# A change to a kernel

A Trainium2 kernel in Tile for eight cores. Each change is traced through the code before it is run; then its result is given, and at the end why.

## The inputs

From the reference program:

~~~python
D_MODEL = 1024
BATCH = 1
SEQ = 512
DEPTH = 1
HEAD_DIM = 64
N_ATT_HEADS = (D_MODEL // 2) // HEAD_DIM
N_RWKV_HEADS = (D_MODEL // 2) // HEAD_DIM
ATT_W = N_ATT_HEADS * HEAD_DIM
RWKV_W = N_RWKV_HEADS * HEAD_DIM
MIX_W = ATT_W + RWKV_W
GRID_W = 64
WIN_H = 8
WIN_W = 16
ROWS_PER_BLOCK = 2
D_DECAY_LORA = 64
D_AAA_LORA = 64
D_GATE_LORA = 128
N_DIR = 2
SHIFT_W = 3 * RWKV_W + N_DIR * D_DECAY_LORA + N_DIR * D_AAA_LORA + D_GATE_LORA
IN_PROJ_W = 3 * ATT_W + SHIFT_W
N_EXPERTS = 32
TOP_K = 4
D_EXPERT = D_MODEL
SWIGLU_ALPHA = 1.702
SWIGLU_LIMIT = 7.0
EXPERT_BLOCK = 128
RMS_EPS = 1e-5
GN_EPS = 64e-5
kernel_name = "hybrid_na2d_birwkv7_moe_block"
_drawn_inputs = setup_float32
def setup_float32(seed: int = 0) -> dict:
    key = jax.random.key(0)
    ks = jax.random.split(key, 32)
    L, D, C = DEPTH, D_MODEL, RWKV_W
    nrm = lambda k, s, sc: jax.random.normal(k, s, jnp.float32) * sc
    return {
        "x": nrm(ks[0], (BATCH, SEQ, D), 1.0),
        "norm1_w": 1.0 + nrm(ks[1], (L, D), 0.05),
        "w_in": nrm(ks[2], (L, D, IN_PROJ_W), D ** -0.5),
        "attn_rpb": nrm(ks[3], (L, N_ATT_HEADS, 2 * WIN_H - 1, 2 * WIN_W - 1), 0.1),
        "attn_norm_w": 1.0 + nrm(ks[4], (L, ATT_W), 0.05),
        "rwkv_mu_prev": jax.random.uniform(ks[5], (L, SHIFT_W), jnp.float32, 0.0, 0.5),
        "rwkv_mu_next": jax.random.uniform(ks[6], (L, SHIFT_W), jnp.float32, 0.0, 0.5),
        "rwkv_w0": nrm(ks[7], (L, N_DIR, C), 0.5),
        "rwkv_w2": nrm(ks[8], (L, N_DIR, D_DECAY_LORA, C), 0.1),
        "rwkv_a0": nrm(ks[9], (L, N_DIR, C), 0.5),
        "rwkv_a2": nrm(ks[10], (L, N_DIR, D_AAA_LORA, C), 0.1),
        "rwkv_g2": nrm(ks[11], (L, D_GATE_LORA, C), D_GATE_LORA ** -0.5),
        "rwkv_k_k": 0.85 + nrm(ks[12], (L, C), 0.05),
        "rwkv_k_a": 1.0 + nrm(ks[13], (L, C), 0.05),
        "rwkv_r_k": nrm(ks[14], (L, N_RWKV_HEADS, HEAD_DIM), 0.1),
        "rwkv_ln_w": 1.0 + nrm(ks[15], (L, C), 0.05),
        "rwkv_ln_b": nrm(ks[16], (L, C), 0.01),
        "w_o": nrm(ks[17], (L, MIX_W, D), MIX_W ** -0.5),
        "norm2_w": 1.0 + nrm(ks[18], (L, D), 0.05),
        "router_w": nrm(ks[19], (L, D, N_EXPERTS), D ** -0.5),
        "router_b": nrm(ks[20], (L, N_EXPERTS), 0.01),
        "expert_w_up": nrm(ks[21], (L, N_EXPERTS, D, 2 * D_EXPERT), D ** -0.5),
        "expert_b_up": nrm(ks[22], (L, N_EXPERTS, 2 * D_EXPERT), 0.01),
        "expert_w_down": nrm(ks[23], (L, N_EXPERTS, D_EXPERT, D), D_EXPERT ** -0.5),
        "expert_b_down": nrm(ks[24], (L, N_EXPERTS, D), 0.01),
        "final_norm_w": 1.0 + nrm(ks[25], (D,), 0.05),
    }
def setup_float32(seed=0):
    import zlib
    import numpy as np
    out = dict(_drawn_inputs(seed))
    spreads = {}
    factors = {'rwkv_ln_b': 7.773, 'expert_b_up': 8.0, 'expert_b_down': 8.0}
    for name, (base, spread) in spreads.items():
        noise = np.random.default_rng([zlib.crc32(name.encode()), seed]).standard_normal(out[name].shape)
        drawn = base * np.exp(spread * noise) if base else spread * noise
        out[name] = __import__('jax').numpy.asarray(drawn.astype(out[name].dtype))
    for name, factor in factors.items():
        out[name] = (out[name] * factor).astype(out[name].dtype)
    return out
def setup_inputs():
    return {k: jnp.asarray(v).astype(jnp.bfloat16) for k, v in setup_float32(0).items()}
~~~

## The kernel

This version passes the check below. Parts that the changes do not touch are left out, as marked.

~~~python
import math
import numpy as np
import concourse.bass as bass
from concourse import mybir
from concourse.kernels.custom_comms.mesh import tile_mesh_einops_device
BF = mybir.dt.bfloat16
F16 = mybir.dt.float16
F32 = mybir.dt.float32
I32 = mybir.dt.int32
U32 = mybir.dt.uint32
ALU = mybir.AluOpType
AF = mybir.ActivationFunctionType
AX = mybir.AxisListType
RG = [list(range(8))]
ALL = ("core_a", "core_b", "hbm")
NEG = -30000.0
SLOTS = 128
def input_shard_spec():
    return {
        "attn_rpb": (None, ALL, None, None),
        "rwkv_w0": (None, None, ALL),
        "rwkv_w2": (None, None, None, ALL),
# ... lines 23 to 40 left out
    il = ((f <= p) & same(64)).astype(np.float32)
    iu = ((f >= p) & same(64)).astype(np.float32)
# ... lines 43 to 45 left out
    ident = np.eye(128, dtype=np.float32)
    colw = np.zeros((128, 64), np.float32)
# ... lines 48 to 74 left out
def kernel(tc, ins, outs):
    nc = tc.nc
    V, S, T, G = nc.vector, nc.scalar, nc.tensor, nc.gpsimd
# ... lines 78 to 81 left out
    bpad = nc.dram_tensor("rpb_pad", [16, 128], BF)
    flip = [0]
    def evac(o, i, scale=None, eng=None):
        e = eng
        if e is None:
            flip[0] ^= 1
            e = "v" if flip[0] else "s"
        if e == "v":
            if scale is None:
                return V.tensor_copy(o, i)
            return V.tensor_scalar(out=o, in0=i, scalar1=float(scale), scalar2=None, op0=ALU.mult)
        if scale is None:
            return S.copy(o, i)
        return S.activation(o, i, AF.Copy, scale=float(scale))
    wpool = tc.alloc_tile_pool(name="wts", bufs=25)
    keep = tc.alloc_tile_pool(name="keep", bufs=1)
    psum = tc.alloc_tile_pool(name="psum", bufs=5, space=bass.MemoryType.PSUM)
    psat = tc.alloc_tile_pool(name="psat", bufs=1, space=bass.MemoryType.PSUM)
    def ps(dt=F32, tag="bank"):
        return (psum if tag == "bank" else psat).tile([128, 512 if dt == F32 else 1024], dt, name=tag, tag=tag)
    cst = keep.tile([128, carr.shape[1]], F16, name="cst")
    ident = cst[:, 0:128]
    cc = lambda k: cst[:, coff[k][0]:coff[k][0] + coff[k][1]]
    bc4 = lambda a: a.unsqueeze(1).to_broadcast([128, 4, 128])
    ph1 = tc.alloc_tile_pool(name="ph1", bufs=1)
    SD = nc.sync.dma_start
    SD(out=cst[:, 0:128], in_=cdram[:, 0:128])
    xts = [wpool.tile([128, 2, 1024], BF, name="wp", tag="w") for _ in range(2)]
    for i in range(4):
        SD(out=xts[i // 2][:, i % 2, :], in_=xin[i * 128:(i + 1) * 128, :])
    rows0 = ph1.tile([8, 128], BF, name="rows0")
    SD(out=rows0[:], in_=ins["norm1_w"][0].rearrange("(a b) -> a b", a=8))
    GD = nc.gpsimd.dma_start
    rows = ph1.tile([15, 128], BF, name="rows")
    V.memset(rows[:], 0.0)
    w0row = ph1.tile([1, 128], BF, name="w0row")
    for nm, r0 in (("rwkv_mu_prev", 0), ("rwkv_mu_next", 5)):
# ... lines 119 to 121 left out
    for nm, r in (("rwkv_k_k", 12), ("rwkv_k_a", 13), ("rwkv_r_k", 14)):
# ... lines 123 to 125 left out
    W = ins["w_in"][0]
    wlo = [wpool.tile([128, 4, 384], BF, name="wlo", tag="w") for _ in range(2)]
    for q in range(2):
        SD(out=wlo[q][:], in_=W[q * 512:(q + 1) * 512, 3072:3456].rearrange("(kt p) c -> p kt c", p=128))
    for nm, r0 in (("rwkv_mu_prev", 0), ("rwkv_mu_next", 5)):
# ... lines 131 to 134 left out
    wrk = wpool.tile([128, 8, 128], BF, name="wrk", tag="w")
    wgrp = wpool.tile([128, 8, 4, 64], BF, name="wp", tag="w")
# ... lines 137 to 141 left out
    w2bd = ph1.tile([128, 128], BF, name="w2bd")
    a2bd = ph1.tile([128, 128], BF, name="a2bd")
# ... lines 144 to 149 left out
    g2 = ph1.tile([128, 64], BF, name="g2")
    SD(out=g2[:], in_=ins["rwkv_g2"][0])
    lnw = ph1.tile([128, 64], BF, name="lnw")
    lnb = ph1.tile([128, 64], BF, name="lnb")
# ... lines 154 to 156 left out
    for q in range(4):
        t = wpool.tile([128, 2, 1024], BF, name="wp", tag="w")
# ... lines 159 to 161 left out
    xm = keep.tile([128, 1024], BF, name="xm")
    SD(out=xm[64:128, :], in_=xin[bass.ds(pid_s * 64, 64), :])
    n2w = keep.tile([64, 1024], BF, name="n2w")
    SD(out=n2w[:], in_=ins["norm2_w"][:, :].to_broadcast([64, 1024]))
    rw = keep.tile([128, 8, 32], BF, name="rw")
    SD(out=rw[:], in_=ins["router_w"][0].rearrange("(kt p) e -> p kt e", p=128))
    rb = keep.tile([64, 32], BF, name="rb")
    SD(out=rb[:], in_=ins["router_b"][:, :].to_broadcast([64, 32]))
    bd = keep.tile([32, 1024], BF, name="bd")
    SD(out=bd[:], in_=ins["expert_b_down"][0])
    bu_r = keep.tile([64, 128], BF, name="bu_r")
    SD(out=bu_r[:], in_=ins["expert_b_up"][0].rearrange("e (t c) -> (e t) c", c=128))
    anr = keep.tile([8, 64], BF, name="anr")
    SD(out=anr[:], in_=ins["attn_norm_w"][0].rearrange("(r c) -> r c", r=8))
    idb = keep.tile([128, 128], BF, name="idb")
# ... lines 177 to 179 left out
    n1v = ph1.tile([128, 8], F32, name="n1v")
    V.tensor_copy(n1v[:], pv0[:, 0:8])
    rp = ph1.tile([16, 128], BF, name="rp")
    V.memset(rp[:], 0.0)
    g2b = ph1.tile([128, 16, 64], BF, name="g2b")
    V.memset(g2b[:], 0.0)
    def warm(n, lhs=None, w=128, rhs=None):
        t = ps(tag="tp")
        for _ in range(n):
            T.matmul(t[0:(lhs if lhs is not None else ident).shape[-1], 0:w], lhsT=ident if lhs is None else lhs,
                     rhs=ident if rhs is None else rhs, start=True, stop=True)
    warm(28)
    xnTs = [wpool.tile([128, 4, 512], F16, name="wp", tag="w") for _ in range(2)]
    ss = ph1.tile([128, 4], F32, name="ss")
    rs = ph1.tile([128, 4], F32, name="rs")
    half = keep.tile([128, 4], F32, name="half")
    V.memset(half[:], -0.5)
    xsl, ptl, pws = {}, {}, []
    def nA(i):
        junk = ph1.tile([128, 1024], BF, name="junk", tag="raw", bufs=4)
        S.activation(junk[:], xts[i // 2][:, i % 2, :], AF.Square, accum_out=ss[:, i:i + 1])
        V.tensor_scalar(out=rs[:, i:i + 1], in0=ss[:, i:i + 1], scalar1=1.0 / 1024, scalar2=1e-5, op0=ALU.mult, op1=ALU.add)
        pws.append(G.tensor_tensor(out=rs[:, i:i + 1], in0=rs[:, i:i + 1], in1=half[:, 0:1], op=ALU.pow))
    def nB(i):
        xsl[i] = ph1.tile([128, 1024], F16, name="xs", tag="raw", bufs=4)
        V.tensor_scalar(out=xsl[i][:], in0=xts[i // 2][:, i % 2, :], scalar1=rs[:, i:i + 1], scalar2=None, op0=ALU.mult)
        ptl[i] = ps(F16)
        for kt in range(8):
            T.transpose(ptl[i][:, kt * 128:(kt + 1) * 128], xsl[i][:, kt * 128:(kt + 1) * 128], ident)
    def nC(i):
        pt = ptl[i]
        tsl = slice(i * 128, (i + 1) * 128)
        V.tensor_tensor(out=xnTs[0][:, :, tsl], in0=pt[:, 0:512].rearrange("p (k t) -> p k t", k=4),
                        in1=n1v[:, 0:4].unsqueeze(2).to_broadcast([128, 4, 128]), op=ALU.mult)
        V.tensor_tensor(out=xnTs[1][:, 0, tsl], in0=pt[:, 512:640], in1=n1v[:, 4:5].to_broadcast([128, 128]), op=ALU.mult)
        for kt in range(5, 8):
            S.activation(xnTs[1][:, kt - 4, tsl], pt[:, kt * 128:(kt + 1) * 128], AF.Copy, scale=n1v[:, kt:kt + 1])
    with tc.manual_schedule(engines={mybir.EngineType.DVE, mybir.EngineType.Activation, mybir.EngineType.PE}):
        nA(0)
        nA(1)
# ... lines 220 to 229 left out
    pw = pws[-1]
    with tc.issue_after(pw.ins):
        G.dma_start(out=rp[0:15, 48:79], in_=ins["attn_rpb"][0, 0])
        G.dma_start(out=bpad[:, :], in_=rp[:])
        bt = bpad[:, :]
        def toep(row0, nrow):
            base = bt[row0:row0 + nrow, 0:64]
            return bass.AP(tensor=base.tensor, offset=base.offset, ap=[[1, 64], [128, nrow], [1, 64]])
        G.dma_start(out=g2b[0:64, 0:15, :], in_=toep(0, 15))
        G.dma_start(out=g2b[64:128, 1:16, :], in_=toep(0, 15))
    def padded(name):
        t = ph1.tile([128, 514], F16, name=name)
        V.memset(t[:, 0:1], 0.0)
        V.memset(t[:, 513:514], 0.0)
        return t
    def proj_half(pt, lhs, h):
        hs = slice(h * 256, h * 256 + 256)
        for kt in range(8):
            T.matmul(pt[:, hs], lhsT=lhs(kt), rhs=xnTs[kt // 4][:, kt % 4, hs], start=(kt == 0), stop=(kt == 7))
    def proj(lhs):
        pt = ps()
        for kt in range(8):
            T.matmul(pt[:], lhsT=lhs(kt), rhs=xnTs[kt // 4][:, kt % 4, :], start=(kt == 0), stop=(kt == 7))
        return pt
    def shift(t, g, rows_=slice(0, 128)):
        sp = ps()
        for j, o in enumerate((1, 0, 2)):
            T.matmul(sp[:], lhsT=diag[rows_, g, j, :], rhs=t[rows_, o:o + 512], start=(j == 0), stop=(j == 2))
        return sp
    E = ph1.tile
    l_dw = lambda kt: wlo[kt // 4][:, kt % 4, 0:128]
    l_da = lambda kt: wlo[kt // 4][:, kt % 4, 128:256]
    l_dg = lambda kt: wlo[kt // 4][:, kt % 4, 256:384]
    l_rk = lambda kt: wrk[:, kt, :]
    l_qv = lambda kt: wgrp[:, kt, 0:2, :].rearrange("p a c -> p (a c)")
    l_kv = lambda kt: wgrp[:, kt, 2:4, :].rearrange("p a c -> p (a c)")
    one_r = keep.tile([128, 128], BF, name="one_r")
    V.memset(one_r[:], 1.0)
# ... lines 268 to 270 left out
    diag = ph1.tile([128, 5, 3, 128], F16, name="diag")
    def mkdiag(g):
        for j, col in enumerate((c0[:, g:g + 1], vec(g), vec(5 + g))):
            V.tensor_scalar(out=diag[:, g, j, :], in0=cc("dup") if g == 0 else ident, scalar1=col, scalar2=None, op0=ALU.mult)
    with tc.manual_schedule(engines={mybir.EngineType.PE, mybir.EngineType.DVE, mybir.EngineType.Activation}):
        pv = ps(BF)
        T.transpose(pv[:, 0:15], rows[:], idb[0:15, 0:15])
        vecs = ph1.tile([128, 16], F32, name="vecs")
        V.tensor_copy(vecs[:, 0:15], pv[:, 0:15])
        vec = lambda r: vecs[:, r:r + 1]
        c0 = ph1.tile([128, 5], F32, name="c0")
        V.tensor_tensor(out=c0[:], in0=vecs[:, 0:5], in1=vecs[:, 5:10], op=ALU.add)
        V.tensor_scalar(out=c0[:], in0=c0[:], scalar1=-1.0, scalar2=1.0, op0=ALU.mult, op1=ALU.add)
        hvec = ph1.tile([128, 3], F32, name="hvec")
        V.tensor_scalar(out=hvec[:, 0:2], in0=vecs[:, 10:12], scalar1=0.5, scalar2=None, op0=ALU.mult)
        V.tensor_scalar(out=hvec[:, 2:3], in0=vec(13), scalar1=-1.0, scalar2=1.0, op0=ALU.mult, op1=ALU.add)
        KK, KA = 12, 13
        rk16 = ph1.tile([128, 1], F16, name="rk16")
        V.tensor_copy(rk16[:], vec(14))
        p_dw, p_rk = ps(), ps()
        proj_half(p_dw, l_dw, 0)
        proj_half(p_rk, l_rk, 0)
        proj_half(p_dw, l_dw, 1)
        t_dw = padded("pdw")
        V.tensor_copy(t_dw[:, 1:513], p_dw[:])
        mkdiag(2)
        proj_half(p_rk, l_rk, 1)
        prk_t = padded("prk_t")
        S.copy(prk_t[:, 1:513], p_rk[:])
        dwp = shift(t_dw, 2)
        mkdiag(0)
        tdw = E([128, 512], F16, name="tdw", tag="q1")
        S.activation(tdw[:], dwp[:], AF.Tanh)
        p_da = ps()
        proj_half(p_da, l_da, 0)
        wps = ps()
        for i in range(4):
            ts = slice(i * 128, (i + 1) * 128)
            T.matmul(wps[:, ts], lhsT=tdw[:, ts], rhs=w2bd[:], start=True, stop=False)
            T.matmul(wps[:, ts], lhsT=one_r[0:1, :], rhs=w0row[:], start=False, stop=True)
        tw = E([128, 4, 128], F16, name="tw")
        S.activation(tw[:].rearrange("p a c -> p (a c)"), wps[:], AF.Tanh, scale=0.5)
        kp = shift(prk_t, 0, slice(64, 128))
        lwt = E([128, 4, 128], F16, name="lwt")
        V.tensor_scalar(out=lwt[:], in0=tw[:], scalar1=al, scalar2=al, op0=ALU.mult, op1=ALU.add)
        kk0 = E([128, 512], F16, name="kk0", tag="q6")
        S.activation(kk0[:], kp[:], AF.Copy, scale=vec(KK))
        sq = E([64, 512], BF, name="sq")
        V.tensor_tensor(out=sq[:], in0=kk0[0:64, :], in1=kk0[0:64, :], op=ALU.mult)
        proj_half(p_da, l_da, 1)
        t_da = padded("pda")
        V.tensor_copy(t_da[:, 1:513], p_da[:])
        ssp = ps()
        for i in range(4):
            T.matmul(ssp[:, i:i + 1], lhsT=sq[:, i * 128:(i + 1) * 128], rhs=one_r[0:64, 0:1], start=True, stop=True)
        rnt = E([128, 4], F32, name="rnt")
        V.tensor_scalar(out=rnt[:], in0=ssp[:, 0:4], scalar1=1e-24, scalar2=None, op0=ALU.max)
        rpow = G.tensor_tensor(out=rnt[:], in0=rnt[:], in1=half[:], op=ALU.pow)
        cums, cprs = ps(), ps()
        for o, mk_ in ((cums, ("iu", "il")), (cprs, ("su", "sl"))):
            for z in range(2):
                zs = slice(z * 64, z * 64 + 64)
                for i in range(4):
                    T.matmul(o[zs, i * 128:(i + 1) * 128], lhsT=lwt[:, i, zs], rhs=cc(mk_[z]), start=True, stop=True)
        mkdiag(3)
        dap = shift(t_da, 3)
        e1 = E([128, 512], F32, name="e1", tag="e1")
        e2 = E([128, 512], F32, name="e2", tag="e2")
        e3 = E([128, 512], F32, name="e3")
        S.activation(e3[:], cums[:], AF.Exp, scale=-1.0)
        S.activation(e2[:], cprs[:], AF.Exp)
        da = E([128, 512], F16, name="da", tag="q2")
        V.tensor_copy(da[:], dap[:])
        araw = ps()
        T.matmul(araw[:], lhsT=a2bd[:], rhs=da[:], start=True, stop=True)
        dr = E([128, 4, 128], F32, name="dr", tag="raw", bufs=4)
        for i in range(4):
            V.tensor_scalar(out=dr[:, i, :], in0=ident, scalar1=rnt[:, i:i + 1], scalar2=None, op0=ALU.mult)
        ta = E([128, 512], F16, name="ta", tag="q3")
        S.activation(ta[:], araw[:], AF.Tanh, bias=hvec[:, 1:2], scale=0.5)
        kf = E([128, 512], F16, name="kf", tag="q5")
        S.copy(kf[:], kp[:])
        S.activation(e1[:], cums[:], AF.Exp)
        rnp = ps()
        T.matmul(rnp[:], lhsT=ones32[:], rhs=dr[:].rearrange("p a c -> p (a c)"), start=True, stop=True)
        aa = E([128, 512], F16, name="aa")
        V.tensor_scalar(out=aa[:], in0=ta[:], scalar1=0.5, scalar2=0.5, op0=ALU.mult, op1=ALU.add)
        kkn = E([128, 512], F16, name="kkn")
        V.tensor_tensor(out=kkn[:], in0=rnp[:], in1=kk0[:], op=ALU.mult)
        akk = E([128, 512], F16, name="akk")
        V.tensor_tensor(out=akk[:], in0=kkn[:], in1=aa[:], op=ALU.mult)
        At = E([128, 512], BF, name="At")
        Bt = E([128, 512], BF, name="Bt")
        Kt = E([128, 512], BF, name="Kt")
        Rt = E([128, 512], BF, name="Rt")
        V.tensor_tensor(out=Bt[:], in0=akk[:], in1=e3[:], op=ALU.mult)
        V.tensor_tensor(out=At[:], in0=kkn[:], in1=e2[:], op=ALU.mult)
        p_qv = proj(l_qv)
        p_kv = proj(l_kv)
        rpj = shift(prk_t, 0, slice(0, 64))
        rf = E([128, 512], F16, name="rf", tag="rf")
        S.copy(rf[:], rpj[:])
    with tc.issue_after(rpow.ins):
        biasm = ph1.tile([128, 16, 64], F16, name="biasm")
        colw = cc("colw").unsqueeze(1).to_broadcast([128, 16, 64])
        G.tensor_tensor(out=biasm[:], in0=g2b[:], in1=colw, op=ALU.mult)
        negm = ph1.tile([128, 64], F16, name="negm")
        G.tensor_scalar(out=negm[:], in0=cc("colw"), scalar1=-NEG, scalar2=NEG, op0=ALU.mult, op1=ALU.add)
        G.tensor_tensor(out=biasm[:], in0=biasm[:], in1=negm[:].unsqueeze(1).to_broadcast([128, 16, 64]), op=ALU.add)
    p_dg = proj(l_dg)
    t_dg = padded("pdg")
    S.copy(t_dg[:, 1:513], p_dg[:])
    mkdiag(4)
    mkdiag(1)
    dgp = shift(t_dg, 4)
    sg = E([128, 512], F16, name="sg")
    S.activation(sg[:], dgp[:], AF.Tanh, scale=0.5)
    G.tensor_scalar(out=sg[:], in0=sg[:], scalar1=0.5, scalar2=0.5, op0=ALU.mult, op1=ALU.add)
    pq = p_qv
    qT = E([128, 512], F16, name="qT")
    V.memset(qT[64:128, :], 0.0)
    S.activation(qT[0:64, :], pq[0:64, :], AF.Copy, scale=0.125)
    pvr = padded("pvr")
    V.memset(pvr[0:64, :], 0.0)
    V.tensor_copy(pvr[64:128, 1:513], pq[64:128, :])
    pk = p_kv
    kv = E([128, 512], F16, name="kv")
    S.copy(kv[:], pk[:])
    vps = ps()
    for i in range(4):
        for j, o in enumerate((1, 0, 2)):
            T.matmul(vps[:, i * 64:(i + 1) * 64], lhsT=pvr[:, i * 128 + o:i * 128 + o + 128],
                     rhs=diag[:, 1, j, 64:128], start=(j == 0), stop=(j == 2))
        T.matmul(vps[:, 256 + i * 64:256 + (i + 1) * 64], lhsT=kv[:, i * 128:(i + 1) * 128],
                 rhs=ident[:, 64:128], start=True, stop=True)
    vt = E([128, 8, 64], F16, name="vt")
    S.copy(vt[:], vps[:].rearrange("p (a c) -> p a c", c=64))
    vr = vt[:, 0:4, :]
    va = vt[:, 4:8, :]
    gps = ps()
    for i in range(4):
        T.matmul(gps[:, i * 64:(i + 1) * 64], lhsT=sg[:, i * 128:(i + 1) * 128], rhs=g2[:], start=True, stop=True)
    gt = E([128, 4, 64], F16, name="gt")
    evac(gt[:], gps[:, 0:256].rearrange("p (a c) -> p a c", c=64), eng="s")
    t1 = E([128, 512], F16, name="t1", tag="q1")
    V.tensor_scalar(out=t1[:], in0=aa[:], scalar1=vec(KA), scalar2=hvec[:, 2:3], op0=ALU.mult, op1=ALU.add)
    kd = E([128, 512], F16, name="kd", tag="q2")
    V.tensor_tensor(out=kd[:], in0=kf[:], in1=t1[:], op=ALU.mult)
    V.tensor_tensor(out=Kt[:], in0=kd[:], in1=e3[:], op=ALU.mult)
    V.tensor_tensor(out=Rt[:], in0=rf[:], in1=e1[:], op=ALU.mult)
    prk = E([128, 512], F16, name="prk", tag="q3")
    G.tensor_tensor(out=prk[:], in0=rf[:], in1=kd[:], op=ALU.mult)
    cps = ps()
    for i in range(4):
        T.matmul(cps[:, i:i + 1], lhsT=prk[:, i * 128:(i + 1) * 128], rhs=rk16[:], start=True, stop=True)
    coef = E([128, 4], F32, name="coef")
    V.tensor_copy(coef[:], cps[:, 0:4])
    D = E([128, 8], F32, name="D")
    V.tensor_copy(D[0:64, :], e1[0:64, :].rearrange("p (c t) -> p c t", t=64)[:, :, 63])
    V.tensor_copy(D[64:128, :], e1[64:128, :].rearrange("p (c t) -> p c t", t=64)[:, :, 0])
    Db = D[:].unsqueeze(2).to_broadcast([128, 8, 64])
    Bh = E([128, 512], F16, name="Bh", tag="q4")
    Kh = E([128, 512], F16, name="Kh", tag="q5")
    v8 = lambda t: t[:].rearrange("p (c t) -> p c t", t=64)
    G.tensor_tensor(out=v8(Bh), in0=v8(Bt), in1=Db, op=ALU.mult)
    G.tensor_tensor(out=v8(Kh), in0=v8(Kt), in1=Db, op=ALU.mult)
    idd = E([128, 64], F16, name="idd")
    V.tensor_copy(idd[0:64, :], ident[0:64, 0:64])
    V.tensor_copy(idd[64:128, :], ident[64:128, 64:128])
    dD = E([128, 8, 64], F32, name="dD", tag="e2")
    G.tensor_tensor(out=dD[:], in0=idd[:].unsqueeze(1).to_broadcast([128, 8, 64]), in1=Db, op=ALU.mult)
    A16 = E([128, 512], F16, name="A16", tag="q6")
    G.tensor_tensor(out=A16[:], in0=kkn[:], in1=e2[:], op=ALU.mult)
    pb = ps(F16)
    pa = ps(F16)
    for i in range(4):
        ts = slice(i * 128, (i + 1) * 128)
        T.transpose(pb[:, ts], Bh[:, ts], ident)
        T.transpose(pb[:, 512 + i * 128:512 + (i + 1) * 128], Kh[:, ts], ident)
        T.transpose(pa[:, ts], A16[:, ts], ident)
    BKt = E([128, 2, 4, 128], F16, name="BKt")
    evac(BKt[:].rearrange("p a b c -> p (a b c)"), pb[:], eng="s")
    RHS = [E([128, 4, 128], F16, name=f"RHS{z}") for z in range(2)]
    pav = pa[:, 0:512].rearrange("p (a c) -> p a c", a=4)
    for z in range(2):
        evac(RHS[z][:, :, 0:64], pav[:, :, z * 64:z * 64 + 64])
    def gram(l, r, z):
        zs = slice(z * 64, z * 64 + 64)
        pt = ps()
        for i in range(4):
            ts = slice(i * 128, (i + 1) * 128)
            T.matmul(pt[:, ts], lhsT=l[zs, ts], rhs=r[zs, ts], start=True, stop=True)
        return pt
    def mk(name, z):
        tag = {"U": "L", "nW": "N", "Vc": "P"}.get(name) or (name[0] if name[0] in "NLYP" and name[1].isdigit() else None)
        if tag:
            return E([128, 512], F16, name=f"{name}{z}", tag=f"{tag}{z}", bufs=1 if tag == "P" else 2)
        return E([128, 512], F16, name=f"{name}{z}")
    def masked(o, p_, m):
        V.tensor_tensor(out=o[:].rearrange("p (a c) -> p a c", a=4), in0=p_[:].rearrange("p (a c) -> p a c", a=4),
                        in1=bc4(cc(m)), op=ALU.mult)
    def raw_copy(p_):
        raw = E([128, 512], F32, name="raw", tag="raw", bufs=4)
        S.copy(raw[:], p_[:])
        return raw
    def pmask(o, p_, m, raw=None):
        raw = raw or raw_copy(p_)
        G.tensor_tensor(out=o[:].rearrange("p (a c) -> p a c", a=4), in0=raw[:].rearrange("p (a c) -> p a c", a=4),
                        in1=bc4(cc(m)), op=ALU.mult)
    st = [{}, {}]
    for z in range(2):
        s = st[z]
        lo, up = ("sl", "su") if z == 0 else ("su", "sl")
        n_p = gram(Bt, At, z)
        l_p = gram(At, Bt, z)
        s["N16"], s["L16"], s["Nc"], s["Lb"] = [mk(n, z) for n in ("N16", "L16", "Nc", "Lb")]
        masked(s["N16"], n_p, up + "16")
        masked(s["L16"], l_p, lo + "16")
        pmask(s["Lb"], l_p, lo + "b")
        s["n_p"] = raw_copy(n_p)
    def mm4(lhs, rhs, w=128):
        pt = ps()
        for i in range(4):
            ws = slice(i * w, (i + 1) * w)
            T.matmul(pt[:, ws], lhsT=lhs[:, i * 128:(i + 1) * 128], rhs=rhs if rhs.shape[-1] == 16 else rhs[:, ws],
                     start=True, stop=True)
        return pt
    def step(fn):
        for z in range(2):
            fn(z, st[z], "s" if z == 0 else "v")
    def sq_step(z, s, a, b, na, nb):
        pn = mm4(s[b], s[a])
        s[na] = mk(na, z)
        evac(s[na][:], pn[:], eng="s")
        if nb:
            pl = mm4(s[a], s[b])
            s[nb] = mk(nb, z)
            evac(s[nb][:], pl[:], eng="v" if z == 0 else "s")
    def xc_step(z, s, n, a, o):
        pt = mm4(s[n], cc("nscol") if a is None else s[a], w=16)
        s[o] = E([128, 64], F16, name=f"{o}{z}")
        if a is None:
            V.tensor_tensor(out=s[o][:].rearrange("p (a c) -> p a c", a=4), in0=pt[:, 0:64].rearrange("p (a c) -> p a c", a=4),
                            in1=cc("scol").unsqueeze(1).to_broadcast([128, 4, 16]), op=ALU.add)
        else:
            V.tensor_tensor(out=s[o][:], in0=pt[:, 0:64], in1=s[a][:], op=ALU.add)
    def mstep(z, s, e, lhs, rhs, o, scale=None):
        pt = mm4(s[lhs], s[rhs])
        s[o] = mk(o, z)
        evac(s[o][:], pt[:], scale=scale, eng="s")
    step(lambda z, s, e: sq_step(z, s, "N16", "L16", "N2", "L2"))
    step(lambda z, s, e: xc_step(z, s, "N16", None, "X2c"))
    step(lambda z, s, e: sq_step(z, s, "N2", "L2", "N4", "L4"))
    step(lambda z, s, e: xc_step(z, s, "N2", "X2c", "X4c"))
    step(lambda z, s, e: sq_step(z, s, "N4", "L4", "N8", None))
    step(lambda z, s, e: xc_step(z, s, "N4", "X4c", "X8c"))
    step(lambda z, s, e: xc_step(z, s, "N8", "X8c", "X16c"))
    def expand(z, s, e):
        s["X16"] = mk("X16", z)
        V.tensor_tensor(out=s["X16"][:].rearrange("p (a k c) -> p a k c", a=4, k=8),
                        in0=s["X16c"][:].rearrange("p (a c) -> p a c", a=4).unsqueeze(2).to_broadcast([128, 4, 8, 16]),
                        in1=cc("m16").rearrange("p (k c) -> p k c", k=8).unsqueeze(1).to_broadcast([128, 4, 8, 16]),
                        op=ALU.mult)
        pt = ps(F16)
        for i in range(4):
            ts = slice(i * 128, (i + 1) * 128)
            T.transpose(pt[:, ts], s["X16"][:, ts], ident)
        s["Y16"] = mk("Y16", z)
        evac(s["Y16"][:], pt[:, 0:512], eng="s")
    step(expand)
    for z in range(2):
        pmask(st[z]["Nc"], None, "suc" if z == 0 else "slc", raw=st[z]["n_p"])
    for z in range(2):
        s = st[z]
        for nm, l in (("QB", Bt), ("QK", Kt)):
            s[nm] = mk(nm, z)
            pmask(s[nm], gram(l, Rt, z), "iu" if z == 0 else "il")
    for z in range(2):
        s = st[z]
        m_p = gram(Kt, At, z)
        s["MT"] = mk("MT", z)
        masked(s["MT"], m_p, "su" if z == 0 else "sl")
        mv = ps()
        for i in range(4):
            T.matmul(mv[:, i * 64:(i + 1) * 64], lhsT=s["MT"][:, i * 128:(i + 1) * 128], rhs=vr[:, i, :], start=True, stop=True)
        evac(RHS[z][:, :, 64:128], mv[:, 0:256].rearrange("p (a c) -> p a c", a=4), eng="s")
        s["RHS"] = RHS[z][:].rearrange("p a c -> p (a c)")
    step(lambda z, s, e: mstep(z, s, e, "Lb", "Y16", "P2"))
    def y32(z, s, e):
        pt = mm4(s["X16"], s["P2"])
        s["Y32"] = mk("Y32", z)
        V.tensor_tensor(out=s["Y32"][:], in0=s["Y16"][:], in1=pt[:], op=ALU.subtract)
    step(y32)
    step(lambda z, s, e: mstep(z, s, e, "Y32", "RHS", "U"))
    step(lambda z, s, e: mstep(z, s, e, "Nc", "U", "Vc"))
    def fin(z, s, e):
        pt = mm4(s["Y32"], s["Vc"])
        s["nW"] = mk("nW", z)
        V.tensor_tensor(out=s["nW"][:], in0=pt[:], in1=s["U"][:], op=ALU.subtract)
        s["nWv"] = s["nW"][:].rearrange("p (a c) -> p a c", a=4)
    step(fin)
    Gt = E([128, 8, 64], F16, name="Gt")
    Hs = E([128, 8, 64], F32, name="Hs", tag="e1")
    for c in range(2):
        cs_ = slice(c * 64, c * 64 + 64)
        gp = ps()
        for z in range(2):
            s = st[z]
            zs = slice(z * 64, z * 64 + 64)
            for i in range(4):
                bt_ = BKt[cs_, 0, i, zs]
                kt_ = BKt[cs_, 1, i, zs]
                T.matmul(gp[zs, i * 64:(i + 1) * 64], lhsT=s["nWv"][cs_, i, 0:64], rhs=bt_, start=True, stop=True)
                o = gp[zs, 256 + i * 64:256 + (i + 1) * 64]
                T.matmul(o, lhsT=kt_, rhs=vr[cs_, i, :], start=True, stop=False)
                T.matmul(o, lhsT=bt_, rhs=s["nWv"][cs_, i, 64:128], start=False, stop=True)
        gv = gp[:].rearrange("p (h a c) -> p h a c", h=2, a=4)
        V.tensor_tensor(out=Gt[:, c::2, :], in0=gv[:, 0], in1=dD[:, c::2, :], op=ALU.add)
        evac(Hs[:, c::2, :], gv[:, 1], eng="s")
    rp_ps = ps()
    for z in range(2):
        s = st[z]
        zs = slice(z * 64, z * 64 + 64)
        for i in range(4):
            ts = slice(i * 128, (i + 1) * 128)
            T.matmul(rp_ps[zs, ts], lhsT=s["nWv"][:, i, 0:64], rhs=s["QB"][:, ts], start=True, stop=True)
    Rp = E([128, 512], F16, name="Rp", tag="rf")
    V.tensor_tensor(out=Rp[:], in0=rp_ps[:], in1=Rt[:], op=ALU.add)
    Zs = E([128, 8, 64], F16, name="Zs")
    V.memset(Zs[0:64, 0, :], 0.0)
    V.memset(Zs[64:128, 7, :], 0.0)
    for n in range(7):
        for z in range(2):
            zs = slice(z * 64, z * 64 + 64)
            a, b = (n, n + 1) if z == 0 else (7 - n, 6 - n)
            if n == 0:
                V.tensor_copy(Zs[zs, b, :], Hs[zs, a, :])
                continue
            zp = ps()
            T.matmul(zp[zs, 0:64], lhsT=Gt[zs, a, :], rhs=Zs[zs, a, :], start=True, stop=True)
            V.tensor_tensor(out=Zs[zs, b, :], in0=zp[zs, 0:64], in1=Hs[zs, a, :], op=ALU.add)
    yp = ps()
    for i in range(4):
        ts = slice(i * 128, (i + 1) * 128)
        yo = slice(i * 64, (i + 1) * 64)
        for z in range(2):
            s = st[z]
            if z == 0:
                T.matmul(yp[:, yo], lhsT=s["QK"][:, ts], rhs=vr[:, i, :], start=True, stop=False)
            T.matmul(yp[:, yo], lhsT=s["QB"][:, ts], rhs=s["nWv"][:, i, 64:128], start=False, stop=False)
        for c in range(2):
            ch = 2 * i + c
            T.matmul(yp[c * 64:c * 64 + 64, yo], lhsT=Rp[:, ch * 64:(ch + 1) * 64], rhs=Zs[:, ch, :], start=False,
                     stop=False, skip_group_check=True)
        T.matmul(yp[:, yo], lhsT=st[1]["QK"][:, ts], rhs=vr[:, i, :], start=False, stop=True)
    warm(8, Zs[:, 7, :], 512, vt[:].rearrange("p a c -> p (a c)"))
    bst = E([128, 4, 6], F32, name="bst")
    mvv = E([128, 4, 2], F32, name="mvv")
    for i in range(4):
        V.bn_stats(out=bst[:, i, :], in_=yp[:, i * 64:(i + 1) * 64])
        V.bn_aggr(out=mvv[:, i, :], in_=bst[:, i, :])
    grs = E([128, 4], F32, name="grs")
    V.tensor_scalar(out=grs[:], in0=mvv[:, :, 1], scalar1=64e-5, scalar2=None, op0=ALU.add)
    G.tensor_tensor(out=grs[:], in0=grs[:], in1=half[:], op=ALU.pow)
    b4 = lambda a: a.unsqueeze(1).to_broadcast([128, 4, 64])
    gw = E([128, 4, 64], F16, name="gw")
    bon = E([128, 4, 64], F32, name="bon")
    bong = E([128, 4, 64], F16, name="bong")
    G.tensor_tensor(out=bon[:], in0=vr, in1=coef[:].unsqueeze(2).to_broadcast([128, 4, 64]), op=ALU.mult)
    G.tensor_tensor(out=bon[:], in0=bon[:], in1=b4(lnb[:]), op=ALU.add)
    G.tensor_tensor(out=bong[:], in0=bon[:], in1=gt[:], op=ALU.mult)
    G.tensor_tensor(out=gw[:], in0=gt[:], in1=b4(lnw[:]), op=ALU.mult)
    yn = E([128, 4, 64], F16, name="yn")
    rk_o = E([128, 4, 64], F16, name="rk_o")
    for i in range(4):
        V.tensor_scalar(out=yn[:, i, :], in0=yp[:, i * 64:(i + 1) * 64], scalar1=mvv[:, i, 0:1], scalar2=grs[:, i:i + 1],
                        op0=ALU.subtract, op1=ALU.mult)
    V.tensor_tensor(out=yn[:], in0=yn[:], in1=gw[:], op=ALU.mult)
    V.tensor_tensor(out=rk_o[:], in0=yn[:], in1=bong[:], op=ALU.add)
    mixs = keep.tile([64, 2, 512], F16, name="mixs")
    aps = None
    ats = ps(tag="ats")
    for i in range(4):
        ts = slice(i * 128, (i + 1) * 128)
        sp = ps(tag="sc")
        T.matmul(sp[:], lhsT=qT[:, ts], rhs=kv[:], start=True, stop=False)
        T.matmul(sp[:], lhsT=cc("flipm"), rhs=biasm[:, 7 - 2 * i:15 - 2 * i, :], start=False, stop=True)
        nm = E([128, 1], F32, name="nm", bufs=2)
        V.reduce_max(out=nm[:], in_=sp[:], axis=AX.X, negate=True)
        pe = E([128, 512], F16, name="pe", bufs=2)
        l = E([128, 1], F32, name="l", bufs=2)
        S.activation(pe[:], sp[:], AF.Exp, bias=nm[:], accum_out=l[:])
        rl = E([128, 1], F32, name="rl", bufs=2)
        V.reciprocal(rl[:], l[:])
        V.tensor_scalar(out=pe[:], in0=pe[:], scalar1=rl[:], scalar2=None, op0=ALU.mult)
        tp = ps(F16, tag="tp")
        for k in range(4):
            T.transpose(tp[:, k * 128:(k + 1) * 128], pe[:, k * 128:(k + 1) * 128], ident)
        pT = E([128, 512], F16, name="pT", bufs=2)
        evac(pT[:], tp[:, 0:512], eng="s")
        for k in range(4):
            T.matmul(ats[0:64, ts], lhsT=va[:, k, :], rhs=pT[:, k * 128:(k + 1) * 128], start=(k == 0), stop=(k == 3))
    evac(mixs[:, 0, :], ats[0:64, :], eng="s")
    rkp = ps(F16)
    for i in range(4):
        T.transpose(rkp[0:64, i * 128:(i + 1) * 128], rk_o[:, i, :], ident)
    evac(mixs[:, 1, :], rkp[0:64, 0:512], eng="v")
    warm(9, rk_o[:, 3, :], 512, vt[:].rearrange("p a c -> p (a c)"))
    mix = keep.tile([128, 8, 64], F16, name="mix")
    tile_mesh_einops_device(tc, mix[0:64], mixs[:, 0, :], rearrange="R p (S f) -> S p R f", replica_groups=RG, stream="a")
    tile_mesh_einops_device(tc, mix[64:128], mixs[:, 1, :], rearrange="R p (S f) -> S p R f", replica_groups=RG, stream="b")
    ph1.release()
    psat.release()
    wpool2 = tc.alloc_tile_pool(name="wts2", bufs=6)
    wu_d, wd_d = ins["expert_w_up"][0], ins["expert_w_down"][0]
    wt = {}
    hist = []
    def load_w(key, src):
        n = len(wt)
        pool = wpool2 if 21 <= n < 27 else wpool
        t = pool.tile([128, 8, 256], BF, name="wp", tag="w")
        d = nc.sync.dma_start(out=t[:], in_=src)
        if len(hist) >= 2:
            tc.add_manual_dep(d.ins, hist[-2].ins.name,
                              mybir.DependencyInfo(mybir.DependencyClass.Sync, mybir.DependencyReason.DATA), reason="throttle")
        hist.append(d)
        wt[key] = t
# ... lines 698 to 707 left out
    ph2 = tc.alloc_tile_pool(name="ph2", bufs=1)
    P2 = ph2.tile
    fnw = P2([64, 1024], BF, name="fnw")
    G.dma_start(out=fnw[:], in_=ins["final_norm_w"][:].unsqueeze(0).to_broadcast([64, 1024]))
    pv2 = ps(BF)
    T.transpose(pv2[0:64, 0:8], anr[:], idb[0:8, 0:8])
# ... lines 714 to 719 left out
    V.tensor_scalar(out=bu[:, :, 8:16], in0=bu[:, :, 8:16], scalar1=1.0, scalar2=None, op0=ALU.add)
# ... lines 721 to 728 left out
    V.tensor_scalar(out=ra[:], in0=ap_[0:64, 0:1], scalar1=1.0 / 512, scalar2=1e-5, op0=ALU.mult, op1=ALU.add)
    G.tensor_tensor(out=ra[:], in0=ra[:], in1=half[0:64, 0:1], op=ALU.pow)
    mxa = P2([64, 8, 64], F16, name="mxa")
    V.tensor_tensor(out=mxa[:], in0=mix[0:64], in1=anw[:].unsqueeze(2).to_broadcast([64, 8, 64]), op=ALU.mult)
    hx = P2([64, 1024], F32, name="hx")
    hw = P2([64, 1024], F16, name="hw")
    jk = P2([64, 1024], BF, name="jk")
    s2 = P2([64, 2], F32, name="s2")
    for hf in range(2):
        hs = slice(hf * 512, (hf + 1) * 512)
        pA = ps()
        pR = ps()
# ... lines 741 to 744 left out
        V.tensor_scalar(out=hx[:, hs], in0=pA[0:64, :], scalar1=ra[:], scalar2=None, op0=ALU.mult)
        V.tensor_tensor(out=hx[:, hs], in0=pR[0:64, :], in1=hx[:, hs], op=ALU.add)
        S.activation(jk[:, hs], hx[:, hs], AF.Square, accum_out=s2[:, hf:hf + 1])
        V.tensor_tensor(out=hw[:, hs], in0=hx[:, hs], in1=n2w[:, hs], op=ALU.mult)
    r2 = P2([64, 1], F32, name="r2")
    def rstd(o, a):
        V.tensor_tensor(out=o, in0=a[:, 0:1], in1=a[:, 1:2], op=ALU.add)
        V.tensor_scalar(out=o, in0=o, scalar1=1.0 / 1024, scalar2=1e-5, op0=ALU.mult, op1=ALU.add)
        G.tensor_tensor(out=o, in0=o, in1=half[0:64, 0:1], op=ALU.pow)
    rstd(r2[:], s2[:])
    hn = P2([64, 1024], F16, name="hn")
    V.tensor_scalar(out=hn[:], in0=hw[:], scalar1=r2[:], scalar2=None, op0=ALU.mult)
# ... lines 757 to 767 left out
    V.scalar_tensor_tensor(out=lg[:], in0=lp[0:64, 0:32], scalar=r2[:], in1=rb[:], op0=ALU.mult, op1=ALU.add)
    t8 = P2([64, 8], F32, name="t8")
    V.max(out=t8[:], in_=lg[:])
    nm4 = P2([64, 1], F32, name="nm4")
    V.tensor_scalar(out=nm4[:], in0=t8[:, 0:1], scalar1=-1.0, scalar2=None, op0=ALU.mult)
# ... lines 773 to 781 left out
    V.match_replace(out=rem[:], in_to_replace=t4[:], in_values=lg[:], imm_value=-3.0e38)
    V.reciprocal(gs[:], gs[:])
    gates = P2([64, 32], F32, name="gates")
    V.scalar_tensor_tensor(out=gates[:], in0=rem[:], scalar=-2.9e38, in1=ex[:], op0=ALU.is_lt, op1=ALU.mult)
# ... lines 786 to 801 left out
        V.tensor_tensor(out=hx[:, hs], in0=pb_[0:64, :], in1=hx[:, hs], op=ALU.add)
# ... lines 803 to 805 left out
    V.tensor_scalar(out=msk, in0=gr[:], scalar1=0.0, scalar2=None, op0=ALU.is_gt)
# ... lines 807 to 812 left out
    T.matmul(ppv, lhsT=tri[:], rhs=msk, start=True, stop=False)
    for d in range(1, 4):
        T.matmul(ppv, lhsT=allone[:], rhs=mskp[:, 3 - d:7 - d, :], start=False, stop=(d == 3))
    posm = P2([128, 4, 4], F32, name="posm")
    V.scalar_tensor_tensor(out=posm[:], in0=ppv, scalar=1.0, in1=msk, op0=ALU.add, op1=ALU.mult)
    V.tensor_scalar(out=posm[:], in0=posm[:], scalar1=-1.0, scalar2=None, op0=ALU.add)
    gr16 = P2([128, 4, 4], F16, name="gr16")
    V.tensor_copy(gr16[:], gr[:])
    NS = SLOTS
# ... lines 822 to 831 left out
        V.tensor_scalar(out=gsl[:], in0=gp_[:, 0:1], scalar1=0.5, scalar2=None, op0=ALU.mult)
# ... lines 833 to 894 left out
        V.tensor_tensor(out=hx[:, hs], in0=fp[0:64, :], in1=hx[:, hs], op=ALU.add)
        S.activation(jk[:, hs], hx[:, hs], AF.Square, accum_out=s2[:, hf:hf + 1])
        V.tensor_tensor(out=hx[:, hs], in0=hx[:, hs], in1=fnw[:, hs], op=ALU.mult)
    rstd(r2[:], s2[:])
    on = P2([64, 1024], BF, name="on")
# ... lines 900 to 903 left out
        V.tensor_scalar(out=on[:, hs], in0=hx[:, hs], scalar1=r2[:], scalar2=None, op0=ALU.mult)
# ... lines 905 to 912 left out
~~~

## The check

Each version is built for the chip and then run in the instruction-level simulator with its race detector on. The run must end, and the outputs must be finite and agree with the reference within bounds. A version can fail by a data race, a semaphore race, a deadlock, NaN or inf, wrong values, a read of memory that it has not written, or a refusal by the build. The simulator fills memory that was never written with NaN and refuses most reads of bytes that still belong to an earlier tile. Tile gives a tile its slot at its first write; tiles of one tag take their slots in the order in which the code first writes them, while other ready work may be reordered; a deadlock over slots is found when the kernel is built.

## Change 1, to the kernel above

~~~diff
--- before.py
+++ after.py
@@ -364,96 +364,7 @@
         Kt = E([128, 512], BF, name="Kt")
         Rt = E([128, 512], BF, name="Rt")
         V.tensor_tensor(out=Bt[:], in0=akk[:], in1=e3[:], op=ALU.mult)
-        V.tensor_tensor(out=At[:], in0=kkn[:], in1=e2[:], op=ALU.mult)
-        p_qv = proj(l_qv)
-        p_kv = proj(l_kv)
-        rpj = shift(prk_t, 0, slice(0, 64))
-        rf = E([128, 512], F16, name="rf", tag="rf")
-        S.copy(rf[:], rpj[:])
-    with tc.issue_after(rpow.ins):
-        biasm = ph1.tile([128, 16, 64], F16, name="biasm")
-        colw = cc("colw").unsqueeze(1).to_broadcast([128, 16, 64])
-        G.tensor_tensor(out=biasm[:], in0=g2b[:], in1=colw, op=ALU.mult)
-        negm = ph1.tile([128, 64], F16, name="negm")
-        G.tensor_scalar(out=negm[:], in0=cc("colw"), scalar1=-NEG, scalar2=NEG, op0=ALU.mult, op1=ALU.add)
-        G.tensor_tensor(out=biasm[:], in0=biasm[:], in1=negm[:].unsqueeze(1).to_broadcast([128, 16, 64]), op=ALU.add)
-    p_dg = proj(l_dg)
-    t_dg = padded("pdg")
-    S.copy(t_dg[:, 1:513], p_dg[:])
-    mkdiag(4)
-    mkdiag(1)
-    dgp = shift(t_dg, 4)
-    sg = E([128, 512], F16, name="sg")
-    S.activation(sg[:], dgp[:], AF.Tanh, scale=0.5)
-    G.tensor_scalar(out=sg[:], in0=sg[:], scalar1=0.5, scalar2=0.5, op0=ALU.mult, op1=ALU.add)
-    pq = p_qv
-    qT = E([128, 512], F16, name="qT")
-    V.memset(qT[64:128, :], 0.0)
-    S.activation(qT[0:64, :], pq[0:64, :], AF.Copy, scale=0.125)
-    pvr = padded("pvr")
-    V.memset(pvr[0:64, :], 0.0)
-    V.tensor_copy(pvr[64:128, 1:513], pq[64:128, :])
-    pk = p_kv
-    kv = E([128, 512], F16, name="kv")
-    S.copy(kv[:], pk[:])
-    vps = ps()
-    for i in range(4):
-        for j, o in enumerate((1, 0, 2)):
-            T.matmul(vps[:, i * 64:(i + 1) * 64], lhsT=pvr[:, i * 128 + o:i * 128 + o + 128],
-                     rhs=diag[:, 1, j, 64:128], start=(j == 0), stop=(j == 2))
-        T.matmul(vps[:, 256 + i * 64:256 + (i + 1) * 64], lhsT=kv[:, i * 128:(i + 1) * 128],
-                 rhs=ident[:, 64:128], start=True, stop=True)
-    vt = E([128, 8, 64], F16, name="vt")
-    S.copy(vt[:], vps[:].rearrange("p (a c) -> p a c", c=64))
-    vr = vt[:, 0:4, :]
-    va = vt[:, 4:8, :]
-    gps = ps()
-    for i in range(4):
-        T.matmul(gps[:, i * 64:(i + 1) * 64], lhsT=sg[:, i * 128:(i + 1) * 128], rhs=g2[:], start=True, stop=True)
-    gt = E([128, 4, 64], F16, name="gt")
-    evac(gt[:], gps[:, 0:256].rearrange("p (a c) -> p a c", c=64), eng="s")
-    t1 = E([128, 512], F16, name="t1", tag="q1")
-    V.tensor_scalar(out=t1[:], in0=aa[:], scalar1=vec(KA), scalar2=hvec[:, 2:3], op0=ALU.mult, op1=ALU.add)
-    kd = E([128, 512], F16, name="kd", tag="q2")
-    V.tensor_tensor(out=kd[:], in0=kf[:], in1=t1[:], op=ALU.mult)
-    V.tensor_tensor(out=Kt[:], in0=kd[:], in1=e3[:], op=ALU.mult)
-    V.tensor_tensor(out=Rt[:], in0=rf[:], in1=e1[:], op=ALU.mult)
-    prk = E([128, 512], F16, name="prk", tag="q3")
-    G.tensor_tensor(out=prk[:], in0=rf[:], in1=kd[:], op=ALU.mult)
-    cps = ps()
-    for i in range(4):
-        T.matmul(cps[:, i:i + 1], lhsT=prk[:, i * 128:(i + 1) * 128], rhs=rk16[:], start=True, stop=True)
-    coef = E([128, 4], F32, name="coef")
-    V.tensor_copy(coef[:], cps[:, 0:4])
-    D = E([128, 8], F32, name="D")
-    V.tensor_copy(D[0:64, :], e1[0:64, :].rearrange("p (c t) -> p c t", t=64)[:, :, 63])
-    V.tensor_copy(D[64:128, :], e1[64:128, :].rearrange("p (c t) -> p c t", t=64)[:, :, 0])
-    Db = D[:].unsqueeze(2).to_broadcast([128, 8, 64])
-    Bh = E([128, 512], F16, name="Bh", tag="q4")
-    Kh = E([128, 512], F16, name="Kh", tag="q5")
-    v8 = lambda t: t[:].rearrange("p (c t) -> p c t", t=64)
-    G.tensor_tensor(out=v8(Bh), in0=v8(Bt), in1=Db, op=ALU.mult)
-    G.tensor_tensor(out=v8(Kh), in0=v8(Kt), in1=Db, op=ALU.mult)
-    idd = E([128, 64], F16, name="idd")
-    V.tensor_copy(idd[0:64, :], ident[0:64, 0:64])
-    V.tensor_copy(idd[64:128, :], ident[64:128, 64:128])
-    dD = E([128, 8, 64], F32, name="dD", tag="e2")
-    G.tensor_tensor(out=dD[:], in0=idd[:].unsqueeze(1).to_broadcast([128, 8, 64]), in1=Db, op=ALU.mult)
-    A16 = E([128, 512], F16, name="A16", tag="q6")
-    G.tensor_tensor(out=A16[:], in0=kkn[:], in1=e2[:], op=ALU.mult)
-    pb = ps(F16)
-    pa = ps(F16)
-    for i in range(4):
-        ts = slice(i * 128, (i + 1) * 128)
-        T.transpose(pb[:, ts], Bh[:, ts], ident)
-        T.transpose(pb[:, 512 + i * 128:512 + (i + 1) * 128], Kh[:, ts], ident)
-        T.transpose(pa[:, ts], A16[:, ts], ident)
-    BKt = E([128, 2, 4, 128], F16, name="BKt")
-    evac(BKt[:].rearrange("p a b c -> p (a b c)"), pb[:], eng="s")
-    RHS = [E([128, 4, 128], F16, name=f"RHS{z}") for z in range(2)]
-    pav = pa[:, 0:512].rearrange("p (a c) -> p a c", a=4)
-    for z in range(2):
-        evac(RHS[z][:, :, 0:64], pav[:, :, z * 64:z * 64 + 64])
+        at_i = V.tensor_tensor(out=At[:], in0=kkn[:], in1=e2[:], op=ALU.mult)
     def gram(l, r, z):
         zs = slice(z * 64, z * 64 + 64)
         pt = ps()
@@ -518,13 +429,86 @@
         pt = mm4(s[lhs], s[rhs])
         s[o] = mk(o, z)
         evac(s[o][:], pt[:], scale=scale, eng="s")
+    with tc.issue_after(at_i.ins):
+        biasm = ph1.tile([128, 16, 64], F16, name="biasm")
+        colw = cc("colw").unsqueeze(1).to_broadcast([128, 16, 64])
+        V.tensor_tensor(out=biasm[:], in0=g2b[:], in1=colw, op=ALU.mult)
+        negm = ph1.tile([128, 64], F16, name="negm")
+        V.tensor_scalar(out=negm[:], in0=cc("colw"), scalar1=-NEG, scalar2=NEG, op0=ALU.mult, op1=ALU.add)
+        V.tensor_tensor(out=biasm[:], in0=biasm[:], in1=negm[:].unsqueeze(1).to_broadcast([128, 16, 64]), op=ALU.add)
+    A16 = E([128, 512], F16, name="A16", tag="q6")
+    G.tensor_tensor(out=A16[:], in0=kkn[:], in1=e2[:], op=ALU.mult)
+    p_qv = proj(l_qv)
     step(lambda z, s, e: sq_step(z, s, "N16", "L16", "N2", "L2"))
     step(lambda z, s, e: xc_step(z, s, "N16", None, "X2c"))
+    pq = p_qv
+    qT = E([128, 512], F16, name="qT")
+    V.memset(qT[64:128, :], 0.0)
+    S.activation(qT[0:64, :], pq[0:64, :], AF.Copy, scale=0.125)
+    pvr = padded("pvr")
+    V.memset(pvr[0:64, :], 0.0)
+    V.tensor_copy(pvr[64:128, 1:513], pq[64:128, :])
+    p_kv = proj(l_kv)
+    pk = p_kv
+    kv = E([128, 512], F16, name="kv")
+    S.copy(kv[:], pk[:])
+    mkdiag(1)
+    vps = ps()
+    for i in range(4):
+        for j, o in enumerate((1, 0, 2)):
+            T.matmul(vps[:, i * 64:(i + 1) * 64], lhsT=pvr[:, i * 128 + o:i * 128 + o + 128],
+                     rhs=diag[:, 1, j, 64:128], start=(j == 0), stop=(j == 2))
+        T.matmul(vps[:, 256 + i * 64:256 + (i + 1) * 64], lhsT=kv[:, i * 128:(i + 1) * 128],
+                 rhs=ident[:, 64:128], start=True, stop=True)
+    vt = E([128, 8, 64], F16, name="vt")
+    S.copy(vt[:], vps[:].rearrange("p (a c) -> p a c", c=64))
+    vr = vt[:, 0:4, :]
+    va = vt[:, 4:8, :]
     step(lambda z, s, e: sq_step(z, s, "N2", "L2", "N4", "L4"))
     step(lambda z, s, e: xc_step(z, s, "N2", "X2c", "X4c"))
+    rpj = shift(prk_t, 0, slice(0, 64))
+    rf = E([128, 512], F16, name="rf", tag="rf")
+    S.copy(rf[:], rpj[:])
+    t1 = E([128, 512], F16, name="t1", tag="q1")
+    V.tensor_scalar(out=t1[:], in0=aa[:], scalar1=vec(KA), scalar2=hvec[:, 2:3], op0=ALU.mult, op1=ALU.add)
+    kd = E([128, 512], F16, name="kd", tag="q2")
+    V.tensor_tensor(out=kd[:], in0=kf[:], in1=t1[:], op=ALU.mult)
+    V.tensor_tensor(out=Kt[:], in0=kd[:], in1=e3[:], op=ALU.mult)
+    V.tensor_tensor(out=Rt[:], in0=rf[:], in1=e1[:], op=ALU.mult)
+    prk = E([128, 512], F16, name="prk", tag="q3")
+    G.tensor_tensor(out=prk[:], in0=rf[:], in1=kd[:], op=ALU.mult)
+    cps = ps()
+    for i in range(4):
+        T.matmul(cps[:, i:i + 1], lhsT=prk[:, i * 128:(i + 1) * 128], rhs=rk16[:], start=True, stop=True)
+    coef = E([128, 4], F32, name="coef")
+    V.tensor_copy(coef[:], cps[:, 0:4])
     step(lambda z, s, e: sq_step(z, s, "N4", "L4", "N8", None))
     step(lambda z, s, e: xc_step(z, s, "N4", "X4c", "X8c"))
     step(lambda z, s, e: xc_step(z, s, "N8", "X8c", "X16c"))
+    for z in range(2):
+        pmask(st[z]["Nc"], None, "suc" if z == 0 else "slc", raw=st[z]["n_p"])
+    D = E([128, 8], F32, name="D")
+    V.tensor_copy(D[0:64, :], e1[0:64, :].rearrange("p (c t) -> p c t", t=64)[:, :, 63])
+    V.tensor_copy(D[64:128, :], e1[64:128, :].rearrange("p (c t) -> p c t", t=64)[:, :, 0])
+    Db = D[:].unsqueeze(2).to_broadcast([128, 8, 64])
+    Bh = E([128, 512], F16, name="Bh", tag="q4")
+    Kh = E([128, 512], F16, name="Kh", tag="q5")
+    v8 = lambda t: t[:].rearrange("p (c t) -> p c t", t=64)
+    G.tensor_tensor(out=v8(Bh), in0=v8(Bt), in1=Db, op=ALU.mult)
+    G.tensor_tensor(out=v8(Kh), in0=v8(Kt), in1=Db, op=ALU.mult)
+    idd = E([128, 64], F16, name="idd")
+    V.tensor_copy(idd[0:64, :], ident[0:64, 0:64])
+    V.tensor_copy(idd[64:128, :], ident[64:128, 64:128])
+    dD = E([128, 8, 64], F32, name="dD", tag="e2")
+    G.tensor_tensor(out=dD[:], in0=idd[:].unsqueeze(1).to_broadcast([128, 8, 64]), in1=Db, op=ALU.mult)
+    p_dg = proj(l_dg)
+    t_dg = padded("pdg")
+    S.copy(t_dg[:, 1:513], p_dg[:])
+    mkdiag(4)
+    dgp = shift(t_dg, 4)
+    sg = E([128, 512], F16, name="sg")
+    S.activation(sg[:], dgp[:], AF.Tanh, scale=0.5)
+    G.tensor_scalar(out=sg[:], in0=sg[:], scalar1=0.5, scalar2=0.5, op0=ALU.mult, op1=ALU.add)
     def expand(z, s, e):
         s["X16"] = mk("X16", z)
         V.tensor_tensor(out=s["X16"][:].rearrange("p (a k c) -> p a k c", a=4, k=8),
@@ -538,13 +522,24 @@
         s["Y16"] = mk("Y16", z)
         evac(s["Y16"][:], pt[:, 0:512], eng="s")
     step(expand)
+    gps = ps()
+    for i in range(4):
+        T.matmul(gps[:, i * 64:(i + 1) * 64], lhsT=sg[:, i * 128:(i + 1) * 128], rhs=g2[:], start=True, stop=True)
+    gt = E([128, 4, 64], F16, name="gt")
+    evac(gt[:], gps[:, 0:256].rearrange("p (a c) -> p a c", c=64), eng="s")
+    pb = ps(F16)
+    pa = ps(F16)
+    for i in range(4):
+        ts = slice(i * 128, (i + 1) * 128)
+        T.transpose(pb[:, ts], Bh[:, ts], ident)
+        T.transpose(pb[:, 512 + i * 128:512 + (i + 1) * 128], Kh[:, ts], ident)
+        T.transpose(pa[:, ts], A16[:, ts], ident)
+    BKt = E([128, 2, 4, 128], F16, name="BKt")
+    evac(BKt[:].rearrange("p a b c -> p (a b c)"), pb[:], eng="s")
+    RHS = [E([128, 4, 128], F16, name=f"RHS{z}") for z in range(2)]
+    pav = pa[:, 0:512].rearrange("p (a c) -> p a c", a=4)
     for z in range(2):
-        pmask(st[z]["Nc"], None, "suc" if z == 0 else "slc", raw=st[z]["n_p"])
-    for z in range(2):
-        s = st[z]
-        for nm, l in (("QB", Bt), ("QK", Kt)):
-            s[nm] = mk(nm, z)
-            pmask(s[nm], gram(l, Rt, z), "iu" if z == 0 else "il")
+        evac(RHS[z][:, :, 0:64], pav[:, :, z * 64:z * 64 + 64])
     for z in range(2):
         s = st[z]
         m_p = gram(Kt, At, z)
@@ -556,6 +551,11 @@
         evac(RHS[z][:, :, 64:128], mv[:, 0:256].rearrange("p (a c) -> p a c", a=4), eng="s")
         s["RHS"] = RHS[z][:].rearrange("p a c -> p (a c)")
     step(lambda z, s, e: mstep(z, s, e, "Lb", "Y16", "P2"))
+    for z in range(2):
+        s = st[z]
+        for nm, l in (("QB", Bt), ("QK", Kt)):
+            s[nm] = mk(nm, z)
+            pmask(s[nm], gram(l, Rt, z), "iu" if z == 0 else "il")
     def y32(z, s, e):
         pt = mm4(s["X16"], s["P2"])
         s["Y32"] = mk("Y32", z)
~~~

### Trace

1. Hunks in order.
   - Hunk 1 cuts the block from `p_qv = proj(l_qv)` to the `RHS` evacuations and names the DVE instruction that writes `At` as `at_i`.
   - Hunk 2, after `mstep`, puts `biasm`/`negm` on V under `issue_after(at_i.ins)`. `A16` (tag q6) and `p_qv` (tag bank) follow. Between the squaring steps go `qT`, `pvr`, `p_kv`, `kv`, `vps`/`vt`, then `rf`, `t1`, `kd`, `Kt`, `Rt`, `prk`, `cps`. The `Nc` masks, `D`, `Bh`, `Kh`, `dD`, and the `p_dg`/`sg` chain come before `expand`.
   - Hunk 3, after `step(expand)`, puts `gps`, `pb`/`pa`, `BKt`, `RHS`.
   - Hunk 4 moves the `QB`/`QK` masks behind `mstep` for P2.

2. Is any name used before it exists? The first `st` loop calls `gram(Bt, At, z)` and `gram(At, Bt, z)`. Both operands are written in the manual block by `V.tensor_tensor(out=Bt[:]...` and `at_i`. It uses neither `Kt` nor `Rt`. `Kt` and `Rt` are written after the second `xc_step`, and their first gram reads are `gram(Kt, At, z)` after `RHS` and `gram(l, Rt, z)` after P2. `Bh` and `Kh` read `Bt` and `Kt` after that write. `vr` first feeds `mv`, after `vt`. `RHS[z][:, :, 64:128]` is written after the list is created. `rpow` is now an unused name. Every read follows a write.

3. Do the diag groups precede their shifts? Group 2, 0 and 3 are made inside the manual block. The moved `shift(prk_t, 0, slice(0, 64))` needs group 0 on rows 0 to 63, made by `mkdiag(0)`. `vps` needs group 1, and `mkdiag(1)` stands just above it. `shift(t_dg, 4)` has `mkdiag(4)` just above. `pvr` is filled in full: edge columns by `padded`, rows 0:64 by memset, rows 64:128 columns 1:513 by the copy from `pq`. Nothing is unwritten.

4. Single-slot tags: does a new first write come before the old tile's last read in code order?
   - q1: `tdw` is last read by `wps`; then `t1`.
   - q2: `da` is read by `araw`; then `kd`.
   - q3: `ta` is read by `aa`; then `prk`.
   - q5: `kf` is read by `kd`, then `Kh` is written later, after the third squaring.
   - q6: `kk0` is read by `sq` and `kkn`, both in the manual block; then `A16`.
   - e2: `e2` is read by `At` and `A16`. `A16` stands before the squaring steps and `dD` after them, so the right reader precedes.
   - e1: `Rt` and `D` read it; `Hs` comes much later.
   - rf: `rf` is read by `Rt` and `prk`; `Rp` comes later.
   All old readers stand before the new writer, so the waits can be met.

5. Tag raw has four slots. In order: `dr`, then raw Lb0, raw n0, raw Lb1, raw n1. Earlier `junk` and `xs` tiles are finished by then. Three slots serve Lb0, n0 and Lb1; n1 takes the slot of `dr` after the `rnp` matmul or that of Lb0 after its Pool mask. n0 and n1 are then held until `pmask(st[z]["Nc"], None, ...)`. Does any raw allocation come between? The four `QB`/`QK` copies come after P2, and the `Nc` masks now stand before `expand`. The two long-held slots are freed first, and even without that two would remain. No cycle forms.

6. Tags N, L, Y and P: is the order of first writes changed? Per z, N16, N2, N4, N8, nW; L16, L2, L4, U; Y16, Y32; P2, Vc. The diff moves none of these. `Nc`, `Lb`, `QB`, `QK`, `MT`, `X16` have names whose second character is no digit or whose first letter is outside the set, so they have own slots. Unchanged.

7. PSUM bank tag, five slots. `p_qv` is written, then pn0, pl0, pn1, pl1, xc0, xc1, and only then are the readers of `pq` traced. Could xc0 wait on `p_qv` while its readers wait on xc0? Slots come from a free pool, so xc0 can take the bank of pn0, which `evac(s[na][:], pn[:], eng="s")` frees; that evacuation needs only a written bank. Were the slots rotated strictly instead, xc0 would take `p_qv`'s bank; its readers, `qT` and the `pvr` copy, depend only on `p_qv` and own-slot tiles, and code outside the manual block may be reordered. Either way it can proceed.

8. Other overlaps of banks. `n_p` and `l_p` hold two banks; `masked` on V, Pool masks through raw, and S copies free them. `pb` and `pa` hold two, released by `evac` to BKt and RHS; their inputs Bh, Kh, A16 are Pool results that need no later bank. `p_dg`, `dgp`, `cps` and `gps` each have an immediate reader. At most about two banks are long-held at once.

9. `vps` has groups i in one bank: for i=0 three matmuls on columns 0:64, then a start on 256:320; for i=3, columns 192:256, then 448:512. The Trainium skill's PSUM page states that a start matmul clears the bits of the whole bank, so an interleaving inside a group would lose a partial sum. Might `kv` readiness interleave them, now that `mkdiag(1)` writes its three j planes just before? The matmuls write one tile, and same-bank TensorE accesses keep queue order in the tile's dependency tracking. Each group therefore finishes before the next start.

10. `biasm` on V: operands `g2b`, `colw` and `negm` are SBUF, all starting at partition 0, so the two-input quadrant hazard of the VectorE page does not arise. Shapes are [128,16,64] with a broadcast. Values reach -30000, within fp16. `g2b` is filled by V.memset and two Pool DMAs, a cross-engine wait that Tile generates. Could this be a cycle, with V waiting on a Pool DMA behind Pool work that waits on V? The DMAs hang on `pw`, `rp`, `bpad` and the memset, all earlier, and the emitted order over engines is one topological order. V may stall, but no wait points forward.

11. `issue_after(at_i.ins)`: the anchor is on DVE, as are the three instructions, and it is earlier. The old anchor `rpow` on Pool goes with its Pool instructions. The edge is satisfiable.

12. Weights: `l_qv`, `l_kv`, `l_dg` are read later, so `wgrp`, `wlo` and `xnTs` hold their wpool slots longer. The later `load_w` traces come after every reader, and those readers do not need expert weights. No SBUF tile is added, so the ph1 total is unchanged. The left-out lines 698 to 707 and 268 to 270 are not touched.

13. Arithmetic: `biasm` has the same formula, now on VectorE; `evac` without `eng` is still called twice in order for RHS; the values are otherwise only reordered. The attention reads `qT`, `kv`, `va`, `biasm` after their writes.

14. Weighing: no fault was found. The riskiest access is the bank held by `p_qv` over six further tiles, closed by the evacuation `evac(s[na][:], pn[:], eng="s")` that frees other banks. Some doubt stays over slots at build time. The forecast is a pass.

Verdict before the run: it passes the check (chance of passing: 86 in 100).

### Result

The version passed the check.

## Why change 1 passed

A near version read memory that it had not written, or went out of bounds:

~~~text
concourse.bass_interp.WorkerFailure: Worker process crashed during simulation: 1 (exit code 1), 2 (exit code 1), 3 (exit code 1), 4 (exit code 1), 5 (exit code 1), 6 (exit code 1), 7 (exit code 1), 8 (exit code 1)
Worker 1 raised RuntimeError: Attempt to read data for sbuf tensor diag_324 (id: 51) accessed memory that's uninitialized
(The other workers' errors are in this exception's `raised`, and on stderr.)
~~~

From that version to this one:

~~~diff
--- before.py
+++ after.py
@@ -453,4 +453,5 @@
     kv = E([128, 512], F16, name="kv")
     S.copy(kv[:], pk[:])
+    mkdiag(1)
     vps = ps()
     for i in range(4):
@@ -505,5 +506,4 @@
     S.copy(t_dg[:, 1:513], p_dg[:])
     mkdiag(4)
-    mkdiag(1)
     dgp = shift(t_dg, 4)
     sg = E([128, 512], F16, name="sg")
~~~

The easiest place to break is the group 1 planes of `diag` that `vps` reads: `rhs=diag[:, 1, j, 64:128]`. Change 1 moves `vps` and `vt` down between the squaring steps, while the `p_dg` chain, where `mkdiag(1)` used to stand, moves further down, to just before `expand`, and so now follows `vps`. The line that keeps it right is `mkdiag(1)` placed directly above `vps = ps()`.

The rule comes from the code and the check: a read must come after the instruction that fills those bytes, and for such a read Tile derives an edge only from a write the code has already made.

The near version had `mkdiag(1)` beside `mkdiag(4)`, after the `vps` matmuls. Its run stopped with `sbuf tensor diag_324` having "accessed memory that's uninitialized". The message does not give the group, but only group 1 is left: groups 2, 0 and 3 are written in the manual block before their shifts, and `mkdiag(4)` precedes `shift(t_dg, 4)` in both versions. Only the place of `mkdiag(1)` differs.

In the kernel before the change, `mkdiag(1)` followed `mkdiag(4)` too, but `vps` came after both.

On a chip. No chip run of this version is shown, and a pass in the simulator leaves that open.

The trace in hindsight. The forecast was right. Step 3 decided it: "`vps` needs group 1, and `mkdiag(1)` stands just above it", the very order the near version lacked. Step 14 ranked the bank held by `p_qv` as riskiest; the recount of six tiles (four from `sq_step`, two from `xc_step`) holds, but the near fault lay in `diag`. Step 12 rests partly on left-out lines, since the printed code defines `load_w` but shows none of its calls. Steps 7 and 8 argued bank release without a full schedule. The pass settles, for the build and the simulator, the doubt over slots and the wait of VectorE on `g2b`.

To carry over. When a consumer or its producer is moved in a Tile kernel, check for each indexed part of a shared tile, such as one group of `diag`, that the instruction filling that part still precedes the read in code order.
